# A change to a kernel

A Trainium2 kernel in Tile for eight cores. Each change is traced through the code before it is run; then its result is given, and at the end why.

## The inputs

From the reference program:

~~~python
D_MODEL = 1024
BATCH = 1
SEQ = 512
DEPTH = 1
HEAD_DIM = 64
N_MIX_HEADS = D_MODEL // HEAD_DIM
HEADS_PER_MIXER = N_MIX_HEADS // 4
GROUP_WIDTH = HEADS_PER_MIXER * HEAD_DIM
Q_BLOCK = 128
MOBA_BLOCK = 256
MOBA_TOPK = 3
MLA_Q_RANK = D_MODEL // 4
MLA_KV_RANK = D_MODEL // 8
MLA_NOPE = HEAD_DIM
MLA_ROPE = HEAD_DIM // 2
MLA_V = HEAD_DIM
ROPE_THETA = 10000.0
DILATED_BRANCHES = ((128, 1), (512, 4), (2048, 16))
SWA_WINDOW = 128
SWA_KV_HEADS = 2
SWA_KV_WIDTH = SWA_KV_HEADS * HEAD_DIM
D_FF = 4 * D_MODEL
EPS = 1e-6
NEG = -1e30
COL_WIDTHS = (GROUP_WIDTH, GROUP_WIDTH, GROUP_WIDTH,
              MLA_Q_RANK, MLA_KV_RANK, MLA_ROPE,
              GROUP_WIDTH, GROUP_WIDTH, GROUP_WIDTH,
              GROUP_WIDTH, SWA_KV_WIDTH, SWA_KV_WIDTH)
IN_COLS = sum(COL_WIDTHS)
kernel_name = "hybrid_parallel_moba_mla_dilated_swa"
_drawn_inputs = setup_float32
def setup_float32(seed: int = 0) -> dict:
    key = jax.random.key(0)
    ks = jax.random.split(key, 24)
    f = jnp.float32
    H = HEADS_PER_MIXER
    w = lambda k, shape, fan_in: jax.random.normal(k, shape, f) * (fan_in ** -0.5)
    g = lambda k, shape: 1.0 + 0.02 * jax.random.normal(k, shape, f)
    return {
        "x": jax.random.normal(ks[0], (BATCH, SEQ, D_MODEL), f),
        "attn_norm_g": g(ks[1], (DEPTH, D_MODEL)),
        "w_in": w(ks[2], (DEPTH, D_MODEL, IN_COLS), D_MODEL),
        "moba_q_g": g(ks[3], (DEPTH, HEAD_DIM)),
        "moba_k_g": g(ks[4], (DEPTH, HEAD_DIM)),
        "mla_qlat_g": g(ks[5], (DEPTH, MLA_Q_RANK)),
        "mla_kvlat_g": g(ks[6], (DEPTH, MLA_KV_RANK)),
        "mla_w_uq": w(ks[7], (DEPTH, MLA_Q_RANK, H * (MLA_NOPE + MLA_ROPE)), MLA_Q_RANK),
        "mla_w_ukv": w(ks[8], (DEPTH, MLA_KV_RANK, H * (MLA_NOPE + MLA_V)), MLA_KV_RANK),
        "mla_q_g": g(ks[9], (DEPTH, MLA_NOPE + MLA_ROPE)),
        "mla_k_g": g(ks[10], (DEPTH, MLA_NOPE + MLA_ROPE)),
        "dil_q_g": g(ks[11], (DEPTH, HEAD_DIM)),
        "dil_k_g": g(ks[12], (DEPTH, HEAD_DIM)),
        "swa_q_g": g(ks[13], (DEPTH, HEAD_DIM)),
        "swa_k_g": g(ks[14], (DEPTH, HEAD_DIM)),
        "swa_sinks": 0.5 * jax.random.normal(ks[15], (DEPTH, H), f),
        "group_out_g": g(ks[16], (DEPTH, 4, GROUP_WIDTH)),
        "w_o": w(ks[17], (DEPTH, D_MODEL, D_MODEL), D_MODEL),
        "mlp_norm_g": g(ks[18], (DEPTH, D_MODEL)),
        "w_up": w(ks[19], (DEPTH, D_MODEL, D_FF), D_MODEL),
        "w_down": w(ks[20], (DEPTH, D_FF, D_MODEL), D_FF),
    }
def setup_float32(seed=0):
    import zlib
    import numpy as np
    out = dict(_drawn_inputs(seed))
    spreads = {}
    factors = {'moba_q_g': 8.0,
     'moba_k_g': 8.0,
     'mla_qlat_g': 7.415,
     'mla_kvlat_g': 4.609,
     'mla_q_g': 6.94,
     'mla_k_g': 7.186,
     'dil_q_g': 8.0,
     'dil_k_g': 8.0,
     'swa_q_g': 8.0,
     'swa_k_g': 8.0,
     'swa_sinks': 8.0,
     'group_out_g': 3.773,
     'mlp_norm_g': 3.826}
    for name, (base, spread) in spreads.items():
        noise = np.random.default_rng([zlib.crc32(name.encode()), seed]).standard_normal(out[name].shape)
        drawn = base * np.exp(spread * noise) if base else spread * noise
        out[name] = __import__('jax').numpy.asarray(drawn.astype(out[name].dtype))
    for name, factor in factors.items():
        out[name] = (out[name] * factor).astype(out[name].dtype)
    return out
def setup_inputs():
    return {k: jnp.asarray(v).astype(jnp.bfloat16) for k, v in setup_float32(0).items()}
~~~

## The kernel

This version passes the check below.

~~~python
import numpy as np
import ml_dtypes
from contextlib import ExitStack
from concourse import mybir, bass
BF = mybir.dt.bfloat16
F16 = mybir.dt.float16
F32 = mybir.dt.float32
I32 = mybir.dt.int32
ACT = mybir.ActivationFunctionType
ALU = mybir.AluOpType
AXL = mybir.AxisListType
G8 = [list(range(8))]
EPS = 1e-6
NEG = -1e30
bf16 = ml_dtypes.bfloat16
def input_shard_spec():
    ab = ("core_a", "core_b")
    al = ("core_a", "core_b", "hbm")
    return {
        "mla_w_uq": (None, None, ab),
        "mla_w_ukv": (None, None, ab),
        "swa_sinks": (None, ab),
        "w_up": (None, None, al),
        "w_down": (None, al, None),
    }
def _consts():
    idx = np.arange(1, 13, dtype=np.float32).reshape(4, 3)
    slopes = np.exp2(-8.0 * idx / 12).astype(np.float32)
    i = np.arange(128)
    pos = np.arange(512).astype(np.float32)
    q, k = i[:, None], i[None, :]
    tri = np.where(k <= q, 0.0, NEG)
    prev = np.where(k > q, 0.0, NEG)
    dil = np.zeros((128, 512))
    for d in range(4):
        rel = q - k + d * 128
        c = ((rel <= 128) * 1 + (rel % 4 == 0) * 1 + (rel % 16 == 0) * 1) * (rel >= 0)
        dil[:, (3 - d) * 128:(4 - d) * 128] = np.where(c > 0, np.log(np.maximum(c, 1)), NEG)
    inv = 1.0 / (10000.0 ** (np.arange(0, 32, 2, dtype=np.float32) / 32))
    ang = pos[None, :] * inv[:, None]
    c, s = np.cos(ang), np.sin(ang)
    cs = np.concatenate([c, c, -s, s], 0).astype(np.float32)
    al = np.zeros((4, 9, 512), np.float32)
    ks = np.zeros((4, 6, 513), np.float32)
    qs = np.ones((4, 6, 512), np.float32)
    for h in range(4):
        for m in range(3):
            v = (slopes[h, m] * pos).astype(np.float32)
            for j in range(3):
                hi = v.astype(np.float16).astype(np.float32)
                al[h, m * 3 + j] = hi
                v = v - hi
        ks[h, 0:3, 0:512] = qs[h, 3:6] = al[h, 6:9]
        ks[h, 3:6, 512] = 1
    p = np.arange(128)
    g = (p[:, None] % 32 == p[None, :] % 32) * 1.0
    sel = np.zeros((128, 4, 64))
    for t in range(4):
        sel[p, t, t * 16 + p % 16] = 1
    dup = np.zeros((128, 128))
    for r in range(64):
        dup[64 + r, r % 32] = dup[64 + r, 32 + r % 32] = 1
    am = np.concatenate([prev, tri, dup[:, 0:64]], 1)
    bm = np.concatenate([tri, dil], 1)
    gl = np.concatenate([g, sel.reshape(128, 256)], 1)
    return (np.eye(128).astype(bf16), am.astype(bf16), bm.astype(bf16), gl.astype(bf16),
            cs, al[:, 0:6].astype(np.float16), ks.astype(np.float16), qs.astype(np.float16))
def kernel(tc, ins, outs):
    nc = tc.nc
    out = outs[0][0]
    id_d, am_d, bm_d, gl_d, cs_d, al_d, ks_d, qs_d = [
        nc.inline_tensor(a, name="kc%d" % i) for i, a in enumerate(_consts())]
    x = ins["x"][0]
    w_in = ins["w_in"][0].rearrange("(k p) c -> p k c", p=128)
    with ExitStack() as st_:
        st_.enter_context(tc.manual_schedule())
        sb = st_.enter_context(tc.sbuf_pool(name="sb", bufs=1))
        wk = st_.enter_context(tc.sbuf_pool(name="wk", bufs=2))
        ps = st_.enter_context(tc.psum_pool(name="ps", bufs=1))
        dma = nc.sync.dma_start
        pdma = nc.gpsimd.dma_start
        identt = sb.tile([128, 128], BF, name="ident")
        nc.scalar.dma_start(out=identt[:], in_=id_d[:, :])
        ident = identt[:]
        xb = sb.tile([128, 4, 1024], BF, name="xb")
        grA = sb.tile([8, 128], BF, name="grA")
        nc.scalar.dma_start(out=grA[:], in_=ins["attn_norm_g"][0].rearrange("(k p) -> k p", p=128))
        grK = sb.tile([3, 128], BF, name="grK")
        grR = sb.tile([3, 128], BF, name="grR")
        grM = sb.tile([2, 128], BF, name="grM")
        sk = sb.tile([65, 1], BF, name="sk")
        grL = sb.tile([16, 128], BF, name="grL")
        pdma(out=grK[0:1, :], in_=ins["mla_kvlat_g"][:, :])
        pdma(out=grK[1:3, :], in_=ins["mla_qlat_g"][0].rearrange("(k p) -> k p", p=128))
        pdma(out=grM[0:1, 0:96], in_=ins["mla_q_g"][:, :])
        pdma(out=grM[1:2, 0:96], in_=ins["mla_k_g"][:, :])
        for m, nm in enumerate(("moba", "dil", "swa")):
            pdma(out=grR[m:m + 1, 0:64], in_=ins[nm + "_q_g"][:, :])
            pdma(out=grR[m:m + 1, 64:128], in_=ins[nm + "_k_g"][:, :])
        wl = sb.tile([128, 8, 448], BF, name="wl")
        dma(out=wl[:, 0:4, 0:416], in_=w_in[:, 0:4, 768:1184])
        ones = sb.tile([128, 128], BF, name="ones")
        nc.vector.memset(ones[:], 1.0)
        ones = ones[:]
        pid = nc.partition_id()
        h = pid // 2
        b = pid % 2
        xo = sb.tile([64, 1024], BF, name="xo")
        dma(out=xo[:], in_=x.rearrange("(t r a) c -> r t a c", t=4, r=8)[bass.ds(pid, 1)][0])
        dma(out=wl[:, 4:8, 0:416], in_=w_in[:, 4:8, 768:1184])
        for i in range(4):
            dma(out=xb[:, i, :], in_=x[i * 128:(i + 1) * 128, :])
        nc.scalar.preload_act_table_set("natural_log_exp_and_others")
        epsc = sb.tile([128, 1], F32, name="epsc")
        nc.vector.memset(epsc[:], EPS)
        bd64 = sb.tile([128, 128], BF, name="bd64")
        nc.vector.memset(bd64[:], 0.0)
        nc.vector.memset(bd64[0:64, 0:64], 1 / 64)
        nc.vector.memset(bd64[64:128, 64:128], 1 / 64)
        ones96 = sb.tile([128, 128], BF, name="ones96")
        nc.vector.memset(ones96[:], 0.0)
        nc.vector.memset(ones96[0:96], 1.0)
        o96s = sb.tile([96, 128], BF, name="o96s")
        nc.vector.memset(o96s[:], 1 / 96)
        latSi = sb.tile([128, 4, 32], I32, name="latS")
        latS = latSi[:].bitcast(F16)
        nc.vector.memset(latSi[0:64, 3, :], 0)
        kT = [sb.tile([70, 513], F16, name="kT%d" % m) for m in range(2)]
        qT = [sb.tile([70, 512], F16, name="qT%d" % m) for m in range(2)]
        for m in range(2):
            nc.vector.memset(qT[m][64:67], 1.0)
        nc.vector.memset(kT[0][0:64, 512:513], 0.0)
        def gains(dst, n, *rows):
            pg_ = ps.tile([128, 16], BF, name="pgf", tag="st", bufs=1)
            o = 0
            for r, k in rows:
                nc.tensor.transpose(pg_[:, o:o + k], r, ident[0:k, 0:k])
                o += k
            nc.vector.tensor_copy(dst, pg_[:, 0:n])
        def dummies(n):
            pw = ps.tile([128, 512], F32, name="pw", tag="mm", bufs=3)
            for _ in range(n):
                nc.tensor.matmul(pw[:, 0:128], ones, ones, start=True, stop=True)
        gal = sb.tile([128, 11], F32, name="gal")
        ga, glt = gal[:, 0:8], gal[:, 8:11]
        xg = sb.tile([128, 8, 4, 128], F16, name="xg")
        rx = sb.tile([128, 4], F32, name="rx")
        def row_d3():
            d3s.clear()
            d3 = sb.tile([3, 512], BF, name="d3")
            nc.gpsimd.tensor_copy(d3[:].rearrange("p (t r a) -> p t r a", t=4, r=8), latAi[:].bitcast(BF)[0:3, :, 3, :].rearrange("p r (t a) -> p t r a", t=4))
            d3s.append(d3)
            return d3
        def row_rx(d3):
            prx = ps.tile([128, 4], F32, name="prx", tag="o", bufs=2)
            for i in range(4):
                nc.tensor.matmul(prx[:, i:i + 1], d3[:, i * 128:(i + 1) * 128], ones[0:3, 0:1], start=True, stop=True)
            lnx = sb.tile([128, 4], F32, name="lnx")
            nc.scalar.activation(lnx[:], prx[:], ACT.Ln)
            nc.scalar.activation(rx[:], lnx[:], ACT.Exp, scale=-0.5)
        e3 = sb.tile([3, 128], BF, name="e3")
        nc.vector.memset(e3[:], EPS)
        def x_T(i, tag="tp", bufs=2):
            tp = ps.tile([128, 8, 128], BF, name="tp", tag=tag, bufs=bufs)
            for k in range(8):
                nc.tensor.transpose(tp[:, k, :], xb[:, i, k * 128:(k + 1) * 128], ident)
            return tp
        def x_ev(i, tp, lo=0, hi=8):
            nc.vector.tensor_tensor(xg[:, lo:hi, i, :], tp[:, lo:hi, :], ga[:, lo:hi].unsqueeze(2).to_broadcast([128, hi - lo, 128]), ALU.mult)
        def x_ev_act(i, tp):
            for k in range(8):
                nc.scalar.activation(xg[:, k, i, :], tp[:, k, :], ACT.Copy, scale=ga[:, k:k + 1])
        xk = lambda k: xg[:, k].rearrange("p b c -> p (b c)")
        soi = sb.tile([128, 4, 66], I32, name="soi")
        so = soi[:].bitcast(BF)
        soq = soi[:].bitcast(F32)[:, :, 64:66]
        wo = sb.tile([128, 2, 4, 1024], BF, name="wo")
        wu = sb.tile([128, 8, 512], BF, name="wu")
        wd = sb.tile([128, 4, 1024], BF, name="wd")
        gls = sb.tile([128, 384], BF, name="gls")
        def late_loads():
            dma(out=gls[:], in_=gl_d[:, :])
            wod = ins["w_o"][0].rearrange("(m2 bb h d) c -> m2 bb d h c", m2=2, bb=2, h=4)
            for bb in range(2):
                for m2 in range(2):
                    dma(out=wo[m2 * 64:(m2 + 1) * 64, bb], in_=wod[m2, bb])
            dma(out=wu[:], in_=ins["w_up"][0].rearrange("(k p) c -> p k c", p=128))
            dma(out=wd[:], in_=ins["w_down"][0].rearrange("(k p) c -> p k c", p=128))
        def rsq(dst, src, bias=None):
            lnt = wk.tile([128, 512], F32, name="ln")
            ln = lnt[:, 0:src.shape[-1]]
            if bias is None:
                nc.scalar.activation(ln, src, ACT.Ln)
            else:
                nc.scalar.activation(ln, src, ACT.Ln, bias=bias)
            nc.scalar.activation(dst, ln, ACT.Exp, scale=-0.5)
        def qk_block(dst, w, i):
            for k in range(8):
                nc.tensor.matmul(dst, w[:, k, :], xg[:, k, i, :], start=(k == 0), stop=(k == 7))
        def qk_pass(w, gq, gk, qT, kT, pqk=None):
            if pqk is None:
                pqk = ps.tile([128, 512], F32, name="pqk", tag="mm", bufs=3)
                for i in range(4):
                    qk_block(pqk[:, i * 128:(i + 1) * 128], w, i)
                    if i % 2:
                        yield
            sqm = wk.tile([128, 512], BF, name="sq", tag="sq", bufs=3)
            nc.scalar.activation(sqm[:], pqk[:], ACT.Square)
            yield
            st = ps.tile([128, 512], F32, name="st", tag="st", bufs=1)
            nc.tensor.matmul(st[:], e3[:], d3s[0][:], start=True, stop=False)
            nc.tensor.matmul(st[:], bd64[:], sqm[:], start=False, stop=True)
            ri = wk.tile([128, 512], F32, name="rinv", tag="rinv")
            rsq(ri[:], st[:])
            yield
            nc.vector.scalar_tensor_tensor(kT[0:64, 0:512], pqk[64:128], gk, ri[64:128], ALU.mult, ALU.mult)
            yield
            nc.vector.scalar_tensor_tensor(qT[0:64], pqk[0:64], gq, ri[0:64], ALU.mult, ALU.mult)
            yield
        d3s = []
        def qk_half(hf, p2, gq, gk, qT, kT):
            c = slice(hf * 256, hf * 256 + 256)
            sqm = wk.tile([128, 256], BF, name="sqh")
            nc.scalar.activation(sqm[:], p2[:], ACT.Square)
            yield
            st = ps.tile([128, 256], F32, name="sth", tag="o", bufs=2)
            nc.tensor.matmul(st[:], e3[:], d3s[0][:, c], start=True, stop=False)
            nc.tensor.matmul(st[:], bd64[:], sqm[:], start=False, stop=True)
            ri = wk.tile([128, 512], F32, name="rinv", tag="rinv")
            rsq(ri[:, 0:256], st[:])
            yield
            nc.vector.scalar_tensor_tensor(kT[0:64, c], p2[64:128], gk, ri[64:128, 0:256], ALU.mult, ALU.mult)
            nc.vector.scalar_tensor_tensor(qT[0:64, c], p2[0:64], gq, ri[0:64, 0:256], ALU.mult, ALU.mult)
            yield
        def v_block(pv, wv, i):
            for k in range(8):
                nc.tensor.matmul(pv[:, i, :], xg[:, k, i, :], wv(k), start=(k == 0), stop=(k == 7))
        def v_rows(vt, wv, tag="o", bufs=2):
            pv = ps.tile([128, 4, 64], F32, name="pv", tag=tag, bufs=bufs)
            for i in range(4):
                v_block(pv, wv, i)
                yield
            v_ev(vt, pv)
            yield
        def v_ev(vt, pv):
            nc.vector.tensor_tensor(vt, pv[:], rx[:].unsqueeze(2).to_broadcast([128, 4, 64]), ALU.mult)
        def unit(m, t, qT, kT, vt, lo, mask, sink=False, rq=None):
            n = (t + 1 - lo) * 128
            e = n + sink
            S = ps.tile([128, 512], F32, name="S", tag="mm", bufs=3)
            qs = qT[:, t * 128:(t + 1) * 128]
            d = max(n - mask.shape[-1], 0)
            if d:
                nc.tensor.matmul(S[:, 0:d], qs, kT[:, lo * 128:lo * 128 + d], start=True, stop=True)
            nc.tensor.matmul(S[:, d:n], qs, kT[:, lo * 128 + d:(t + 1) * 128], start=True, stop=False)
            nc.tensor.matmul(S[:, d:n], ident, mask[:, mask.shape[-1] - (n - d):], start=False, stop=True)
            if sink:
                nc.tensor.matmul(S[:, n:e], qs, kT[:, 512:513], start=True, stop=True)
            yield
            nm = wk.tile([128, 1], F32, name="nm", bufs=4)
            nc.vector.tensor_reduce(nm[:], S[:, 0:e], AXL.X, ALU.max, negate=True)
            if rq is not None:
                nc.vector.tensor_tensor(nm[:], nm[:], rq[:, t:t + 1], ALU.mult)
            P = wk.tile([128, 512], BF, name="P", bufs=3)
            l = wk.tile([128, 1], F32, name="l", bufs=4)
            if rq is not None:
                nc.scalar.activation(P[:, 0:e], S[:, 0:e], ACT.Exp, bias=nm[:], scale=rq[:, t:t + 1], accum_out=l[:])
            else:
                nc.scalar.activation(P[:, 0:e], S[:, 0:e], ACT.Exp, bias=nm[:], accum_out=l[:])
            yield
            pt = ps.tile([128, 4, 128], BF, name="pt", tag="tp", bufs=2)
            nb = n // 128
            for j in range(nb):
                nc.tensor.transpose(pt[:, j, :], P[:, j * 128:(j + 1) * 128], ident)
            PT = wk.tile([128, 4, 128], BF, name="PT", bufs=3)
            nc.vector.tensor_copy(PT[:, 0:nb, :], pt[:, 0:nb, :])
            rl = wk.tile([128, 1], F32, name="rl", bufs=4)
            nc.vector.reciprocal(rl[:], l[:])
            yield
            po = ps.tile([128, 64], F32, name="po", tag="o", bufs=2)
            for j in range(nb):
                nc.tensor.matmul(po[:], PT[:, j, :], vt(lo + j), start=(j == 0), stop=(j == nb - 1))
            ov = so[:, t, m * 64:(m + 1) * 64]
            nc.scalar.activation(ov, po[:], ACT.Copy, scale=rl[:])
            yield
            j2 = wk.tile([128, 64], BF, name="j2")
            nc.vector.scalar_tensor_tensor(j2[:], ov, 1.0, ov, ALU.mult, ALU.mult, accum_out=soq[:, t, m:m + 1])
            yield
        def pipeline(units):
            live = []
            units = list(units)
            while units or live:
                if units:
                    live.insert(0, units.pop(0))
                for u in list(live):
                    if next(u, "end") == "end":
                        live.remove(u)
        def role_a():
            wq = sb.tile([128, 8, 128], BF, name="wqA")
            dma(out=wq[:, :, 0:64], in_=w_in[:, :, bass.ds(h * 64 + 1952, 64)])
            dma(out=wq[:, :, 64:128], in_=w_in[:, :, bass.ds((h // 2) * 64 + 2208, 64)])
            wuq = sb.tile([128, 2, 128], BF, name="wuq")
            dma(out=wuq[:, :, 0:96], in_=ins["mla_w_uq"][0].rearrange("(k p) c -> p k c", p=128))
            wukv = sb.tile([128, 128], BF, name="wukv")
            dma(out=wukv[:], in_=ins["mla_w_ukv"][0])
            cs = sb.tile([128, 512], F32, name="cs")
            dma(out=cs[64:128], in_=cs_d[:, :])
            am = sb.tile([128, 320], BF, name="am")
            wv = sb.tile([128, 8, 64], BF, name="wvA")
            dma(out=am[:], in_=am_d[:, :])
            dma(out=kT[0][64:70, :], in_=ks_d[bass.ds(h, 1)][0])
            dma(out=qT[0][64:70, :], in_=qs_d[bass.ds(h, 1)][0])
            dma(out=sk[64:65, :], in_=ins["swa_sinks"][0:1, :])
            nc.gpsimd.memset(wv[0:1, 0, 0:1], 0.0)
            dma(out=wv[:], in_=w_in[:, :, bass.ds((h // 2) * 64 + 2336, 64)])
            tri, prevtri, dup = am[:, 128:256], am[:, 0:256], am[:, 256:320]
            nc.gpsimd.tensor_copy(wuq[:, :, 96:112], wuq[:, :, 80:96])
            nc.gpsimd.tensor_copy(wuq[:, :, 112:128], wuq[:, :, 64:80])
            nc.gpsimd.tensor_copy(kT[0][64:65, 512:513], sk[64:65, :])
            csg = sb.tile([128, 512], F32, name="csg")
            pqk = ps.tile([128, 512], F32, name="pqk", tag="mm", bufs=3)
            nc.vector.tensor_scalar(csg[64:128], cs[64:128], gr[64:128, 1:2], None, ALU.mult)
            for i in range(3):
                qk_block(pqk[:, i * 128:(i + 1) * 128], wq, i)
            lat = lambda c, lo=0, hi=128: latA[lo:hi, :, c, :].rearrange("p r (t a) -> p t r a", t=4)
            o4 = lambda ap: ap.rearrange("p (t r a) -> p t r a", t=4, r=8)
            kvn = sb.tile([128, 512], F16, name="kvn")
            sqk = wk.tile([128, 512], BF, name="sq", tag="sq", bufs=3)
            d3 = row_d3()
            nc.gpsimd.tensor_copy(o4(kvn[:]), lat(0))
            gate()
            late_loads()
            pn = ps.tile([128, 512], F32, name="pn", tag="mm", bufs=3)
            nc.tensor.matmul(o4(pn[0:64, :]), wukv[:, 0:64], lat(0), start=True, stop=True)
            pq = ps.tile([128, 512], F32, name="pq", tag="mm", bufs=3)
            for j in range(2):
                nc.tensor.matmul(o4(pq[:]), wuq[:, j, :], lat(1 + j), start=(j == 0), stop=(j == 1))
            krc = sb.tile([128, 512], F16, name="krc")
            nc.vector.tensor_tensor(o4(krc[64:128]), lat(3, 64), o4(csg[64:128]), ALU.mult)
            nc.vector.tensor_tensor(o4(sqk[64:96]), lat(3, 64, 96), lat(3, 64, 96), ALU.mult)
            nc.tensor.matmul(pn[64:128, :], dup[64:128, :], krc[64:128], start=True, stop=True)
            qk_block(pqk[:, 384:512], wq, 3)
            qk = qk_pass(wq, gs[0:64, 3:4], gr[64:128, 4:5], qT[0], kT[0], pqk)
            sqq = wk.tile([128, 512], BF, name="sq", tag="sq", bufs=3)
            nc.scalar.activation(sqq[:], pq[:], ACT.Square, scale=float(96 ** -0.5))
            nc.scalar.activation(sqk[0:64], pn[0:64], ACT.Square)
            next(qk)
            prq = ps.tile([128, 4], F32, name="prq", tag="o", bufs=2)
            for i in range(4):
                nc.tensor.matmul(prq[:, i:i + 1], sqq[:, i * 128:(i + 1) * 128], ones96[:, 0:1], start=True, stop=True)
            st = ps.tile([128, 512], F32, name="st", tag="tp", bufs=2)
            nc.tensor.matmul(st[:], o96s[0:96], sqk[0:96], start=True, stop=True)
            rk = wk.tile([128, 512], F32, name="rinv", tag="rinv")
            rsq(rk[:], st[:], bias=epsc[:])
            lnq = sb.tile([128, 4], F32, name="lnq")
            nc.scalar.activation(lnq[:], prq[:], ACT.Ln, bias=epsc[:])
            rq = sb.tile([128, 4], F32, name="rq")
            nc.scalar.activation(rq[:], lnq[:], ACT.Exp, scale=-0.5)
            row_rx(d3)
            next(qk)
            vt = sb.tile([128, 4, 64], BF, name="vtA")
            qTm = sb.tile([128, 512], F16, name="qTm")
            nc.vector.scalar_tensor_tensor(qTm[64:128], pq[64:128], gs[64:128, 0:1], cs[64:128], ALU.mult, ALU.mult)
            nc.vector.tensor_scalar(qTm[0:64], pq[0:64], gs[0:64, 0:1], None, ALU.mult)
            vm = sb.tile([128, 4, 64], BF, name="vm")
            pvm = ps.tile([128, 4, 64], F32, name="pvm", tag="o", bufs=2)
            for i in range(4):
                nc.tensor.matmul(pvm[:, i, :], kvn[:, i * 128:(i + 1) * 128], wukv[:, 64:128], start=True, stop=True)
            nc.vector.tensor_copy(vm[:], pvm[:])
            kTm = sb.tile([128, 512], F16, name="kTm")
            nc.vector.scalar_tensor_tensor(kTm[:], pn[:], gk1[:], rk[:], ALU.mult, ALU.mult)
            us = [unit(0, t, qTm, kTm, lambda j: vm[:, j, :], 0, tri, rq=rq) for t in range(4)]
            us += [unit(1, t, qT[0], kT[0], lambda j: vt[:, j, :], max(t - 1, 0), prevtri, sink=True) for t in range(4)]
            pipeline([us[0], us[1], qk, v_rows(vt[:], lambda k: wv[:, k], "st", 1)] + us[2:])
        def role_b():
            wq = [sb.tile([128, 8, 128], BF, name="wqB%d" % m) for m in range(2)]
            wv = sb.tile([128, 8, 2, 64], BF, name="wvB")
            bm = sb.tile([128, 640], BF, name="bm")
            for m, o in enumerate((0, 1184)):
                if m:
                    nc.gpsimd.memset(bm[0:1, 0:1], 0.0)
                    nc.gpsimd.memset(wq[1][0:1, 0, 0:1], 0.0)
                    dma(out=bm[:], in_=bm_d[:, :])
                dma(out=wq[m][:, :, 0:64], in_=w_in[:, :, bass.ds(h * 64 + o, 64)])
                dma(out=wq[m][:, :, 64:128], in_=w_in[:, :, bass.ds(h * 64 + o + 256, 64)])
                dma(out=kT[m][64:67, 0:512], in_=al_d[bass.ds(h, 1)][0][m * 3:m * 3 + 3, :])
                dma(out=wv[:, :, m, :], in_=w_in[:, :, bass.ds(h * 64 + o + 512, 64)])
            vt = sb.tile([128, 2, 4, 64], BF, name="vtB")
            p2 = [ps.tile([128, 256], F32, name="pqh%d" % f, tag="mm", bufs=3) for f in range(2)]
            hq = [qk_half(f, p2[f], gs[0:64, 1:2], gr[64:128, 2:3], qT[0], kT[0]) for f in range(2)]
            qk1 = qk_pass(wq[1], gs[0:64, 2:3], gr[64:128, 3:4], qT[1][0:67], kT[1][0:67, 0:512])
            blk = lambda i: qk_block(p2[i // 2][:, (i % 2) * 128:(i % 2) * 128 + 128], wq[0], i)
            blk(0)
            blk(1)
            blk(2)
            next(hq[0])
            d3 = row_d3()
            gate()
            late_loads()
            next(hq[0])
            blk(3)
            next(hq[1])
            next(hq[1])
            row_rx(d3)
            next(hq[0])
            v0 = v_rows(vt[:, 0], lambda k: wv[:, k, 0, :], "st", 1)
            v1 = v_rows(vt[:, 1], lambda k: wv[:, k, 1, :], "o", 2)
            next(v0)
            next(v0)
            next(v0)
            us = [unit(m, t, qT[m][0:67], kT[m][0:67, 0:512], lambda j, m=m: vt[:, m, j, :], 0, bm[:, 0:128] if m == 0 else bm[:, 128:640])
                  for m in range(2) for t in range(4)]
            pipeline([us[0], qk1, v0, hq[1], us[1], us[2], v1, us[3]] + us[4:])
        def gate():
            nc.gpsimd.tensor_copy(wo[0:1, 0, 0, 0:1], latA[0:1, 0, 0, 0:1])
            pdma(out=grL[0:8, :], in_=ins["mlp_norm_g"][0].rearrange("(k p) -> k p", p=128))
            gog = ins["group_out_g"][0].rearrange("(m2 bb) (h d) -> m2 bb h d", m2=2, h=4)
            for m2 in range(2):
                for bb in range(2):
                    pdma(out=grL[8 + bb * 4:12 + bb * 4, m2 * 64:(m2 + 1) * 64], in_=gog[m2, bb])
        r1i = sb.tile([128, 4, 66], I32, name="r1i")
        r1 = r1i[:].bitcast(BF)
        latAi = sb.tile([128, 8, 4, 32], I32, name="latA")
        latA = latAi[:].bitcast(F16)
        ev = [sb.tile([128, 8, 4, 64], BF, name="ev%d" % j) for j in range(2)]
        r3 = [sb.tile([128, 1024], BF, name="r3_%d" % t) for t in range(4)]
        fa = sb.tile([128, 4, 1024], BF, name="fa")
        with tc.collective(replica_groups=G8, shared_outs=[latAi[:], r1i[:], ev[0][:], ev[1][:], fa[:]] + [r[:] for r in r3], sems=9) as cc:
            S_ = list(cc.sems)
            dummies(22)
            gains(gal[:], 11, (grA[:], 8), (grK[:], 3))
            pxo = ps.tile([128, 8, 64], BF, name="pxo", tag="tp", bufs=2)
            for k in range(8):
                nc.tensor.transpose(pxo[:, k, :], xo[:, k * 128:(k + 1) * 128], ident[0:64, 0:64])
            dummies(9)
            cpw = lambda kk: [nc.vector.tensor_copy(wl[:, kk * 4:kk * 4 + 4, o:o + 16], wl[:, kk * 4:kk * 4 + 4, i:i + 16]) for o, i in ((416, 400), (432, 384))]
            cpw(0)
            xgo = sb.tile([128, 8, 64], F16, name="xgo")
            for k in (0, 4):
                nc.vector.tensor_tensor(xgo[:, k:k + 4], pxo[:, k:k + 4], ga[:, k:k + 4].unsqueeze(2).to_broadcast([128, 4, 64]), ALU.mult)
            junk = wk.tile([128, 1024], BF, name="junk")
            sso = sb.tile([64, 1], F32, name="sso")
            nc.scalar.activation(junk[0:64], xo[:], ACT.Square, accum_out=sso[:])
            lno = sb.tile([64, 1], F32, name="lno")
            nc.scalar.activation(lno[:], sso[:], ACT.Ln, bias=epsc[0:64], scale=1.0 / 1024)
            rxo = sb.tile([64, 3], F32, name="rxo")
            nc.scalar.activation(rxo[:, 2:3], lno[:], ACT.Exp, scale=-0.5)
            ms = sb.tile([64, 2], F32, name="ms")
            m3 = sb.tile([64, 3], BF, name="m3")
            nc.vector.tensor_scalar(ms[:, 0:1], sso[:], 1.0 / 1024, EPS, ALU.mult, ALU.add)
            nc.vector.tensor_copy(m3[:, 0:1], ms[:, 0:1])
            cpw(1)
            nc.vector.tensor_tensor(ms[:, 1:2], ms[:, 0:1], m3[:, 0:1], ALU.subtract)
            nc.vector.tensor_copy(m3[:, 1:2], ms[:, 1:2])
            for j in range(2):
                nc.vector.scalar_tensor_tensor(rxo[:, j:j + 1], rxo[:, 2:3], 1.0 / (128 << j), rxo[:, 2:3], ALU.mult, ALU.mult)
            nc.vector.tensor_tensor(m3[:, 2:3], ms[:, 1:2], m3[:, 1:2], ALU.subtract)
            dl = sb.tile([64, 3, 64], F16, name="dl")
            nc.vector.tensor_scalar(dl[:, 2, :], ident[0:64, 0:64], rxo[:, 2:3], None, ALU.mult)
            plat = ps.tile([64, 448], F32, name="plat", tag="mm", bufs=3)
            for k in range(8):
                if k == 4:
                    dummies(4)
                nc.tensor.matmul(plat[:], xgo[:, k, :], wl[:, k, :], start=(k == 0), stop=(k == 7))
            tp0 = x_T(0)
            tp1 = x_T(1)
            latr = sb.tile([64, 448], F16, name="latr")
            nc.vector.tensor_copy(latr[:, 256:448], plat[:, 256:448])
            nc.vector.tensor_copy(latr[:, 0:256], plat[:, 0:256])
            ssl = sb.tile([64, 2], F32, name="ssl")
            jl = sb.tile([64, 384], BF, name="jl")
            nc.scalar.activation(jl[:, 256:384], latr[:, 256:384], ACT.Square, accum_out=ssl[:, 0:1])
            nc.vector.scalar_tensor_tensor(jl[:, 0:256], latr[:, 0:256], 1.0, latr[:, 0:256], ALU.mult, ALU.mult, accum_out=ssl[:, 1:2])
            lnl = sb.tile([64, 2], F32, name="lnl")
            for j in range(2):
                nc.scalar.activation(lnl[:, j:j + 1], ssl[:, j:j + 1], ACT.Ln, bias=epsc[0:64], scale=rxo[:, j:j + 1])
            rl_ = sb.tile([64, 2], F32, name="rl_")
            nc.scalar.activation(rl_[:], lnl[:], ACT.Exp, scale=-0.5)
            plt = ps.tile([128, 4, 64], F32, name="plt", tag="o", bufs=2)
            pl3 = ps.tile([128, 64], F32, name="pl3", tag="st", bufs=1)
            nc.tensor.matmul(pl3[0:3, :], m3[:], ident[0:64, 0:64], start=True, stop=True)
            nc.tensor.matmul(pl3[64:128, :], latr[:, 384:448], dl[:, 2, :], start=True, stop=True)
            nc.gpsimd.tensor_copy(grM[:, 96:112], grM[:, 80:96])
            nc.gpsimd.tensor_copy(grM[:, 112:128], grM[:, 64:80])
            gr = sb.tile([128, 5], F32, name="gr")
            nc.scalar.activation(latSi[:].bitcast(BF)[0:3, 3, :], pl3[0:3, :], ACT.Copy)
            nc.scalar.activation(latS[64:128, 3, :], pl3[64:128, :], ACT.Copy)
            dummies(8)
            x_ev(0, tp0, 0, 4)
            for j in range(2):
                nc.vector.tensor_scalar(dl[:, j, :], ident[0:64, 0:64], rl_[:, j:j + 1], rxo[:, 2:3], ALU.mult, ALU.mult)
            nc.tensor.matmul(plt[:, 0, :], latr[:, 256:384], dl[:, 0, :], start=True, stop=True)
            for j in range(2):
                nc.tensor.matmul(plt[:, 1 + j, :], latr[:, j * 128:(j + 1) * 128], dl[:, 1, :], start=True, stop=True)
            nc.vector.tensor_tensor(latS[:, 0:3, :], plt[:, 0:3, :], glt.unsqueeze(2).to_broadcast([128, 3, 64]), ALU.mult)
            tp2 = x_T(2, "mm", 3)
            inc = cc.remote_dma_broadcast_einops(latAi[:].rearrange("p r k c -> p r (k c)"), latSi[:].rearrange("p k c -> p (k c)"), remote_sem=S_[8], repeat="R p f -> S p R f")
            cc.wait_inc(S_[8], inc, acquire=[latAi[:]])
            x_ev(0, tp0, 4, 8)
            gains(gr[:], 5, (grM[:], 2), (grR[:], 3))
            gs = sb.tile([128, 4], F32, name="gs")
            nc.gpsimd.tensor_scalar(gs[:, 0:1], gr[:, 0:1], float(96 ** -0.5), None, ALU.mult)
            nc.gpsimd.tensor_scalar(gs[0:64, 1:4], gr[0:64, 2:5], 0.125, None, ALU.mult)
            gk1 = sb.tile([128, 1], F32, name="gk1")
            nc.gpsimd.memset(gk1[64:128], 1.0)
            nc.gpsimd.tensor_copy(gk1[0:64], gr[0:64, 1:2])
            x_ev_act(2, tp2)
            dummies(8)
            tp3 = x_T(3)
            x_ev(1, tp1)
            x_ev(3, tp3)
            with tc.If(b == 1) as cmp:
                role_b()
            with cmp.Else():
                role_a()
            identf = sb.tile([128, 128], F32, name="identf")
            nc.gpsimd.tensor_copy(identf[:], ident)
            gsumf = sb.tile([128, 128], F32, name="gsumf")
            nc.gpsimd.tensor_copy(gsumf[:], gls[:, 0:128])
            gl = sb.tile([128, 16], F32, name="gl")
            gains(gl[:], 16, (grL[:], 16))
            sel = gls[:, 128:384].rearrange("p (t c) -> p t c", t=4)
            pxo = ps.tile([128, 8, 64], BF, name="pxo", tag="tp", bufs=2)
            for k in range(8):
                nc.tensor.transpose(pxo[:, k, :], xo[:, k * 128:(k + 1) * 128], ident[0:64, 0:64])
            xoT = sb.tile([128, 8, 64], BF, name="xoT")
            nc.vector.tensor_copy(xoT[:], pxo[:])
            inc = cc.remote_dma_broadcast_einops(r1i[:], soi[:], remote_sem=S_[0], rearrange="R (S a) t f -> S (R a) t f")
            cc.wait_inc(S_[0], inc, acquire=[r1i[:]])
            sq1 = sb.tile([128, 8], F32, name="sq1")
            nc.vector.tensor_copy(sq1[:].rearrange("p (t m) -> p t m", t=4), r1i[:].bitcast(F32)[:, :, 64:66])
            pg = ps.tile([128, 8], F32, name="pg", tag="st", bufs=1)
            nc.tensor.matmul(pg[:], gsumf[:], sq1[:], start=True, stop=True)
            lg = sb.tile([128, 8], F32, name="lg")
            nc.scalar.activation(lg[:], pg[:], ACT.Ln, bias=epsc[:], scale=1.0 / 256)
            rg = sb.tile([128, 8], F32, name="rg")
            nc.scalar.activation(rg[:], lg[:], ACT.Exp, scale=-0.5)
            dg = sb.tile([128, 8, 128], BF, name="dg")
            pot = ps.tile([128, 4, 128], F32, name="pot", tag="mm", bufs=3)
            for j in range(8):
                t, m2 = j // 2, j % 2
                if j % 4 == 3:
                    nc.scalar.activation(dg[:, j, :], ident, ACT.Copy, scale=rg[:, j:j + 1])
                else:
                    (nc.gpsimd if j % 4 == 2 else nc.vector).tensor_scalar(dg[:, j, :], ident, rg[:, j:j + 1], None, ALU.mult)
                nc.tensor.matmul(pot[m2 * 64:(m2 + 1) * 64, t, :], r1[:, t, m2 * 64:(m2 + 1) * 64], dg[:, j, :], start=True, stop=True)
            oT = sb.tile([128, 2, 4, 64], BF, name="oT")
            for bb in range(2):
                nc.vector.tensor_tensor(
                    oT[:, bb].rearrange("p h (t a) -> p t h a", t=4),
                    pot[:].rearrange("p t (h b a) -> p b t h a", h=4, b=2)[:, 1 - bb],
                    gl[:, 8 + bb * 4:12 + bb * 4].unsqueeze(1).unsqueeze(3).to_broadcast([128, 4, 4, 16]), ALU.mult)
            py = ps.tile([128, 8, 64], F32, name="py", tag="mm", bufs=3)
            xmT = sb.tile([128, 8, 64], F32, name="xmT")
            xs = [sb.tile([128, 4, 64], BF, name="xs%d" % j) for j in range(2)]
            for j in range(2):
                for f in range(j * 4, j * 4 + 4):
                    for bb in range(2):
                        for hh in range(4):
                            nc.tensor.matmul(py[:, f, :], wo[:, bb, hh, f * 128:(f + 1) * 128], oT[:, bb, hh], start=(bb + hh == 0), stop=(bb + hh == 4))
                fs = slice(j * 4, j * 4 + 4)
                nc.vector.tensor_tensor(xmT[:, fs, :], py[:, fs, :], xoT[:, fs, :], ALU.add)
                nc.vector.tensor_tensor(xs[j][:], xmT[:, fs, :], gl[:, j * 4:j * 4 + 4].unsqueeze(2).to_broadcast([128, 4, 64]), ALU.mult)
                inc = cc.remote_dma_broadcast_einops(ev[j][:].rearrange("p r k c -> p r (k c)"), xs[j][:].rearrange("p k c -> p (k c)"), remote_sem=S_[1 + j], repeat="R p f -> S p R f")
                cc.wait_inc(S_[1 + j], inc, acquire=[ev[j][:]])
            uT = sb.tile([128, 4, 512], BF, name="uT")
            tags = (("mm", 3), ("mm", 3), ("o", 2), ("o", 2))
            pus = [ps.tile([128, 512], F32, name="pu%d" % f, tag=tags[f][0], bufs=tags[f][1]) for f in range(4)]
            for kk in range(2):
                for f in range(4):
                    for k in range(kk * 4, kk * 4 + 4):
                        nc.tensor.matmul(pus[f][:].rearrange("p (r c) -> p r c", r=8), wu[:, k, f * 128:(f + 1) * 128], ev[k // 4][:, :, k % 4, :], start=(k == 0), stop=(k == 7))
            for f in range(4):
                ur = wk.tile([128, 512], BF, name="ur")
                nc.scalar.activation(ur[:].rearrange("p (t r a) -> p t r a", t=4, r=8), pus[f][:].rearrange("p (r t a) -> p t r a", r=8, t=4), ACT.Relu)
                nc.vector.tensor_tensor(uT[:, f, :], ur[:], ur[:], ALU.mult)
            sqx = sb.tile([128, 8, 64], BF, name="sqx")
            nc.scalar.activation(sqx[:].rearrange("p k c -> p (k c)"), xmT[:].rearrange("p k c -> p (k c)"), ACT.Square)
            pss = ps.tile([64, 1], F32, name="pss", tag="st", bufs=1)
            for k in range(8):
                nc.tensor.matmul(pss[:], sqx[:, k, :], ones[:, 0:1], start=(k == 0), stop=(k == 7))
            r2 = sb.tile([64, 1], F32, name="r2")
            nc.vector.tensor_scalar(r2[:], pss[:], 1.0 / 1024, EPS, ALU.mult, ALU.add)
            nc.vector.reciprocal(r2[:], r2[:])
            xm = sb.tile([64, 2, 512], F32, name="xm")
            for j in range(2):
                pxm = ps.tile([64, 4, 128], F32, name="pxm", tag="tp", bufs=2)
                for k in range(4):
                    nc.tensor.transpose(pxm[:, k, :], xmT[:, j * 4 + k, :], identf[:])
                nc.scalar.activation(xm[:, j, :], pxm[:].rearrange("p k c -> p (k c)"), ACT.Copy)
            pf = [ps.tile([64, 512], F32, name="pf%d" % j, tag="o", bufs=2) for j in range(2)]
            for t in range(4):
                part = wk.tile([128, 1024], BF, name="part", bufs=4)
                for hf in range(2):
                    pd = ps.tile([128, 512], F32, name="pd", tag="mm", bufs=3)
                    for f in range(4):
                        nc.tensor.matmul(pd[:], uT[:, f, t * 128:(t + 1) * 128], wd[:, f, hf * 512:(hf + 1) * 512], start=(f == 0), stop=(f == 3))
                    if hf == 0:
                        nc.vector.tensor_copy(part[:, 0:512], pd[:])
                    else:
                        nc.scalar.activation(part[:, 512:1024], pd[:], ACT.Copy)
                inc = cc.remote_dma_broadcast_einops(r3[t][:], part[:], remote_sem=S_[3 + t], rearrange="R (S a) c -> S (R a) c")
                cc.wait_inc(S_[3 + t], inc, acquire=[r3[t][:]])
            for t in range(4):
                for hf in range(2):
                    nc.tensor.matmul(pf[hf][:], sel[:, t, :], r3[t][:, hf * 512:(hf + 1) * 512], start=(t == 0), stop=(t == 3))
            fo = sb.tile([64, 1024], BF, name="fo")
            for hf in range(2):
                nc.vector.scalar_tensor_tensor(fo[:, hf * 512:(hf + 1) * 512], pf[hf][:], r2[:], xm[:, hf, :], ALU.mult, ALU.add)
            inc = cc.remote_dma_broadcast_einops(fa[:], fo[:], remote_sem=S_[7], repeat="R (t a) c -> S (R a) t c", sizes={"t": 4})
            cc.wait_inc(S_[7], inc, acquire=[fa[:]])
            for t in range(4):
                dma(out=out[t * 128:(t + 1) * 128, :], in_=fa[:, t, :])
~~~

## The check

Each version is built for the chip and then run in the instruction-level simulator with its race detector on. The run must end, and the outputs must be finite and agree with the reference within bounds. A version can fail by a data race, a semaphore race, a deadlock, NaN or inf, wrong values, a read of memory that it has not written, or a refusal by the build. The simulator fills memory that was never written with NaN and refuses most reads of bytes that still belong to an earlier tile. Tile gives a tile its slot at its first write; tiles of one tag take their slots in the order in which the code first writes them, while other ready work may be reordered; a deadlock over slots is found when the kernel is built. The race detector takes semaphore waits and drains, with what follows from them, as order. Queue order serves between TensorE's matmuls and transposes, except in the row-tile case below; on another engine it does not order a compute instruction's write after an earlier compute instruction's read, whatever the distance. It also counts as data races, when nothing orders them, two engines on one PSUM bank and 32-partition quadrant, reads included; two matmuls from different row tiles of one tiling mode into one bank and quadrant; and two Pool instructions in which different Q7 cores both read or both write the same 16 partitions, the cores being counted from each operand's start partition. A wait on an engine's compute instruction covers its earlier compute instructions. Most reads of SBUF or PSUM bytes last written under another tensor's name are refused, padding included.

## Change 1, to the kernel above

~~~diff
--- before.py
+++ after.py
@@ -197,12 +197,12 @@
         def qk_block(dst, w, i):
             for k in range(8):
                 nc.tensor.matmul(dst, w[:, k, :], xg[:, k, i, :], start=(k == 0), stop=(k == 7))
-        def qk_pass(w, gq, gk, qT, kT, pqk=None):
+        def qk_pass(w, gq, gk, qT, kT, pqk=None, split=False):
             if pqk is None:
                 pqk = ps.tile([128, 512], F32, name="pqk", tag="mm", bufs=3)
                 for i in range(4):
                     qk_block(pqk[:, i * 128:(i + 1) * 128], w, i)
-                    if i % 2:
+                    if i < 3:
                         yield
             sqm = wk.tile([128, 512], BF, name="sq", tag="sq", bufs=3)
             nc.scalar.activation(sqm[:], pqk[:], ACT.Square)
@@ -211,7 +211,11 @@
             nc.tensor.matmul(st[:], e3[:], d3s[0][:], start=True, stop=False)
             nc.tensor.matmul(st[:], bd64[:], sqm[:], start=False, stop=True)
             ri = wk.tile([128, 512], F32, name="rinv", tag="rinv")
-            rsq(ri[:], st[:])
+            ln = wk.tile([128, 512], F32, name="ln")
+            nc.scalar.activation(ln[:], st[:], ACT.Ln)
+            if split:
+                yield
+            nc.scalar.activation(ri[:], ln[:], ACT.Exp, scale=-0.5)
             yield
             nc.vector.scalar_tensor_tensor(kT[0:64, 0:512], pqk[64:128], gk, ri[64:128], ALU.mult, ALU.mult)
             yield
@@ -291,7 +295,9 @@
             units = list(units)
             while units or live:
                 if units:
-                    live.insert(0, units.pop(0))
+                    u = units.pop(0)
+                    if u is not None:
+                        live.insert(0, u)
                 for u in list(live):
                     if next(u, "end") == "end":
                         live.remove(u)
@@ -376,19 +382,19 @@
             wq = [sb.tile([128, 8, 128], BF, name="wqB%d" % m) for m in range(2)]
             wv = sb.tile([128, 8, 2, 64], BF, name="wvB")
             bm = sb.tile([128, 640], BF, name="bm")
+            dma(out=bm[:, 0:128], in_=bm_d[:, 0:128])
             for m, o in enumerate((0, 1184)):
                 if m:
-                    nc.gpsimd.memset(bm[0:1, 0:1], 0.0)
                     nc.gpsimd.memset(wq[1][0:1, 0, 0:1], 0.0)
-                    dma(out=bm[:], in_=bm_d[:, :])
                 dma(out=wq[m][:, :, 0:64], in_=w_in[:, :, bass.ds(h * 64 + o, 64)])
                 dma(out=wq[m][:, :, 64:128], in_=w_in[:, :, bass.ds(h * 64 + o + 256, 64)])
                 dma(out=kT[m][64:67, 0:512], in_=al_d[bass.ds(h, 1)][0][m * 3:m * 3 + 3, :])
                 dma(out=wv[:, :, m, :], in_=w_in[:, :, bass.ds(h * 64 + o + 512, 64)])
+            dma(out=bm[:, 128:640], in_=bm_d[:, 128:640])
             vt = sb.tile([128, 2, 4, 64], BF, name="vtB")
             p2 = [ps.tile([128, 256], F32, name="pqh%d" % f, tag="mm", bufs=3) for f in range(2)]
             hq = [qk_half(f, p2[f], gs[0:64, 1:2], gr[64:128, 2:3], qT[0], kT[0]) for f in range(2)]
-            qk1 = qk_pass(wq[1], gs[0:64, 2:3], gr[64:128, 3:4], qT[1][0:67], kT[1][0:67, 0:512])
+            qk1 = qk_pass(wq[1], gs[0:64, 2:3], gr[64:128, 3:4], qT[1][0:67], kT[1][0:67, 0:512], None, True)
             blk = lambda i: qk_block(p2[i // 2][:, (i % 2) * 128:(i % 2) * 128 + 128], wq[0], i)
             blk(0)
             blk(1)
@@ -405,12 +411,13 @@
             next(hq[0])
             v0 = v_rows(vt[:, 0], lambda k: wv[:, k, 0, :], "st", 1)
             v1 = v_rows(vt[:, 1], lambda k: wv[:, k, 1, :], "o", 2)
-            next(v0)
-            next(v0)
-            next(v0)
+            for _ in range(4):
+                next(v0)
             us = [unit(m, t, qT[m][0:67], kT[m][0:67, 0:512], lambda j, m=m: vt[:, m, j, :], 0, bm[:, 0:128] if m == 0 else bm[:, 128:640])
                   for m in range(2) for t in range(4)]
-            pipeline([us[0], qk1, v0, hq[1], us[1], us[2], v1, us[3]] + us[4:])
+            next(us[0])
+            next(hq[1])
+            pipeline([us[0], qk1, us[1], v0, us[2], us[3], v1, None, None, None] + us[4:])
         def gate():
             nc.gpsimd.tensor_copy(wo[0:1, 0, 0, 0:1], latA[0:1, 0, 0, 0:1])
             pdma(out=grL[0:8, :], in_=ins["mlp_norm_g"][0].rearrange("(k p) -> k p", p=128))
~~~

### Trace

1. The diff, hunk by hunk.
 - `qk_pass` gains `split=False`, and its yield test goes from `if i % 2` to `if i < 3`. This touches `pqk` (tag "mm", 3 slots).
 - The `rsq(ri[:], st[:])` call becomes an explicit `ln` tile (wk, [128,512] F32), a Ln, an optional yield and an Exp. This touches `st`, `ri` and `ln`.
 - `pipeline` accepts `None` as an empty slot.
 - `role_b` loads `bm` as two DMAs, columns 0:128 first and 128:640 last. One gpsimd memset of `bm` goes.
 - `qk1` is made with `None, True`.
 - `v0` is advanced four times instead of three. `us[0]` and `hq[1]` are advanced once outside the pipeline, and the list is reordered with three `None` entries.

2. `qk_pass` yields. With `pqk=None` the stages are: 1 block 0, 2 block 1, 3 block 2, 4 block 3 plus Square, 5 `st` matmuls plus Ln, 6 Exp, 7 `kT`, 8 `qT`, 9 end. Role A passes its own `pqk` and leaves `split` False, so its stages stay Square, st/Ln/Exp, kT, qT. Its two `next(qk)` calls still finish `ri` before the pipeline. Closed.

3. `ln`. Is it still legal and alive across the yield? ScalarE reads `st` in PSUM and writes fp32 in SBUF, then reads `ln` back, as `rsq` did. `ln` has at least two buffers, and nothing else in role B's pipeline calls `rsq` between stages 5 and 6. The Ln-to-Exp dependency on one engine is a tracked tile dependency. Closed.

4. `bm`. Does each reader follow its DMA? `bm_d` is 640 wide ([128, 128+512]). `bm[:, 0:128]` is the mask of m = 0 units and `bm[:, 128:640]` that of m = 1 units. Both DMAs are written in the code before any unit, so both reads depend on them. The removed memset wrote one element that the DMA then overwrote; no value came from it. Closed.

5. Before the pipeline. `hq[0]` has had three nexts, so `kT[0]` and `qT[0]` columns 0:256 are written. `next(us[0])` then does stage 1 of unit (0,0): n = 128, d = 0, reading `qT[:, 0:128]` and `kT[:, 0:128]`. Those are written. `next(hq[1])` is its third next and writes columns 256:512. From there, `p2[0]` and `p2[1]` have no accesses left. Closed.

6. `v0` before the pipeline. `v_rows` reads:
 `for i in range(4): v_block(pv, wv, i); yield`, then `v_ev(vt, pv)`.
 Next 1 does block 0, next 2 block 1, next 3 block 2, next 4 block 3 and stops at the yield. Thus after `for _ in range(4): next(v0)` the matmuls are done, but `v_ev` has not been issued. `vt[:, 0]` is unwritten until a fifth next.

7. Question: does the fifth next of `v0` come before the first read of `vt[:, 0, 0, :]`? Unit stages: 1 S, 2 max/Exp, 3 transposes/PT, 4 `po` matmul with `vt(lo + j)`, 5 `j2`. The list is `[us[0], qk1, us[1], v0, us[2], ...]`, and `us[0]` enters with stage 1 already done. Each round inserts one entry at the front and steps every live generator, newest first.
 - Round 1: live [u0]. u0 does stage 2.
 - Round 2: live [qk1, u0]. qk1 stage 1; u0 stage 3.
 - Round 3: live [u1, qk1, u0]. u1 stage 1; qk1 stage 2; u0 stage 4.
 - Round 4: live [v0, u1, qk1, u0]. v0 does `v_ev`.
 u0's stage 4 in round 3 has nb = 1 and lo = 0, and issues `nc.tensor.matmul(po[:], PT[:, 0, :], vt(0), ...)`, reading `vt[:, 0, 0, :]`. The only writer of that half is `v_ev` in round 4.

8. Does anything else write `vtB` earlier? `vt = sb.tile([128, 2, 4, 64], BF, name="vtB")` is a new tile. Its writers are `v_ev` of v0 and of v1, and v1 enters in round 7. No memset or DMA touches it. So the first access to the whole tile in code order is a read.

9. Could the scheduler put `v_ev` ahead of the matmul? Dependencies follow the code's order of accesses: the read comes first, so the later `v_ev` is a write after a read and is held behind it. Reordering cannot turn it into the producer.

10. Check against the old list `[us[0], qk1, v0, hq[1], us[1], ...]` with three earlier nexts and `us[0]` fresh. u0 stage 4 fell in round 4; v0 did block 3 in round 3 and `v_ev` in round 4, ahead of u0 because newer entries are stepped first. The old order had no spare round. The new one moves u0 a round earlier, while `v_ev` stays in round 4. The count agrees with a passing version before and a fault now.

11. Remaining slots, "mm". `pqk` lives from round 2 to round 9. S1 comes in round 3, S2 in round 5, S3 in round 6. With S0 released in round 1's stage 2 and S1 in round 4, S2 and S3 find slots from the free pool while `pqk` stays. Role A already needs a free pool rather than strict rotation: there u0's S is written while the older `pqk` is still held, and `pn` and `pq` are released. Closed.

12. "st" and "o". `pv` of v0 holds the single "st" slot until round 4; qk1's `st` comes in round 6. v1's `pv` holds one "o" slot in rounds 7 to 11, and each `po` opens and closes within one stage on the other. Closed.

13. Second mixer. Entries 8 to 10 are `None`, so u4 starts in round 11. qk1 writes `kT[1]` in round 8 and `qT[1]` in round 9. v1's `v_ev` is in round 11 and u4's stage 4 in round 14. Closed. Units u1 to u3 reach stage 4 in rounds 6, 8 and 9, after round 4. Closed.

14. Weighing. One fault stands, and it holds on every schedule: unit (0,0) in role B multiplies by `vt[:, 0, 0, :]` before any instruction has written `vtB`. Here the check refuses this matmul's read, of unwritten memory or of a tile without a slot, before any NaN or wrong value could reach an output. The forecast is a failure as a read of memory never written. NaN would be the next consequence if that read were let through.

Verdict before the run: it reads memory that it has not written, or goes out of bounds (chance of passing: 3 in 100).

### Result

The version read memory that it had not written, or went out of bounds.

~~~text
concourse.bass_interp.WorkerFailure: Worker process crashed during simulation: 2 (exit code 1), 4 (exit code 1), 6 (exit code 1), 8 (exit code 1)
Worker 2 raised RuntimeError: Attempt to read data for sbuf tensor vtB_402 (id: 64) accessed memory that's uninitialized
(The other workers' errors are in this exception's `raised`, and on stderr.)
~~~

## Trying a fix

Step 7 found this. The `vtB_402` of the message is role B's `vtB` tile, and workers 2, 4, 6 and 8 fit the `b == 1` cores if workers count from 1. The reordered `pipeline([...])` line lets `us[0]` read it before `v0` issues `v_ev`; a repair has to put `v_ev` first.

~~~diff
--- before.py
+++ after.py
@@ -418,5 +418,5 @@
             next(us[0])
             next(hq[1])
-            pipeline([us[0], qk1, us[1], v0, us[2], us[3], v1, None, None, None] + us[4:])
+            pipeline([us[0], qk1, v0, us[1], us[2], us[3], v1, None, None, None] + us[4:])
         def gate():
             nc.gpsimd.tensor_copy(wo[0:1, 0, 0, 0:1], latA[0:1, 0, 0, 0:1])
~~~

`v0` now enters in round 3 and is stepped before `us[0]`, so `v_ev` precedes the first `po` matmul. `us[1]` enters in round 4; later entries keep their rounds. Tag "mm" holds at most `pqk` and two `S` tiles, three in all, and "st" is freed before round 6. The risk left is a race fault that the crash hid, or a slot fault in the new order, chiefly `S` of `us[3]` being placed while `pqk` is held; role A shows that this works. Chance of passing: 90 in 100.

The patched version passed the check.

The pass confirms that `v_ev` of `v0` now precedes the first read of `vtB`, and that no race or value fault lay hidden behind the crash; the patched version was not run on a chip. The swap cures the fault and adds no wait beyond the true dependency. It gives up only the early entry of `us[1]`, now round 4. A fifth `next(v0)` before the pipeline would also supply the write; no run tried it.

## Why change 1 failed

The deciding rule is code order: a read depends on writes written before it, and a later writer is merely held behind the read. `pipeline` fixes that order by its rounds and its newest-first stepping. Before the change, `v_ev` and stage 4 of `us[0]` fell in one round, and the newer entry `v0` was stepped first.

A chip would be harmed too (not run): the matmul would take stale SBUF bytes as V, giving wrong attention for the first 128 rows of the `m == 0` head on each `b == 1` core.

The trace in hindsight. The forecast was right, by the true cause. Step 7 decided it; step 6's count of five nexts and step 10's comparison with the old order recount correctly. Step 14 also mentioned "a tile without a slot", but forecast a read of memory never written, and the message agrees. Steps 11 to 13 recount correctly for the failing list. That version reached the simulator, so the build found no deadlock over its slots, though step 11 leans partly on how role A's slots must behave. Its crash could not confirm the values of step 13. The patched version, where `us[1]` enters and reaches its stage 4 one round later and `us[2]`, `us[3]`, `v1` and `us[4:]` keep their rounds, passed. That bears out the slot and value arguments for those rounds, and agrees with step 14 that one fault stands.

To carry over. When generators are advanced before a round-based pipeline or their entries are reordered, recount for each producer and consumer the round of its writing stage and of its first reading stage, including the newest-first order within a round.
